# A change to a kernel

A Trainium2 kernel in Tile. Each change is traced through the code before it is run; then its result is given, and at the end why.

## The inputs

From the reference program:

~~~python
D_MODEL = 1024
BATCH = 1
SEQ = 256
DEPTH = 1
DEC_BATCH = 1
DEC_SEQ = 32
PAST_LEN = 256
CHUNK = 64
A_HEADS = 4
A_HEAD_DIM = 256
A_WIDTH = A_HEADS * A_HEAD_DIM
B_HEADS = 8
B_HEAD_DIM = 128
B_WIDTH = B_HEADS * B_HEAD_DIM
IDX_HEADS = 8
IDX_DIM = 64
TOPK_MAX = 256
Q_BLOCK = 16
N_BUCKETS = 32
MAX_DISTANCE = 128
LN_EPS = 1e-5
HEAD_NORM_EPS = 1e-6
DN_ALPHA = (2 * DEPTH) ** 0.25
DN_BETA = (8 * DEPTH) ** -0.25
COL_SIZES = (A_WIDTH, A_WIDTH, A_WIDTH, A_WIDTH, A_WIDTH, A_HEADS, A_HEADS,
             B_WIDTH, B_WIDTH, B_WIDTH, B_WIDTH, IDX_HEADS * IDX_DIM, IDX_DIM, IDX_HEADS,
             D_MODEL, D_MODEL)
IN_COLS = sum(COL_SIZES)
kernel_name = 'hybrid_mlstm_dsa_stream_step'
_drawn_inputs = setup_inputs
def setup_inputs(seed: int = 0) -> dict:
    key = jax.random.key(seed)
    ks = jax.random.split(key, 20)
    nrm = lambda i, shape: jax.random.normal(ks[i], shape, jnp.float32)
    return {
        'x_prompt': nrm(0, (BATCH, SEQ, D_MODEL)),
        'x_sample': nrm(1, (DEC_BATCH, DEC_SEQ, D_MODEL)),
        'cache_k': nrm(2, (DEC_BATCH, PAST_LEN, B_HEADS, B_HEAD_DIM)),
        'cache_v': nrm(3, (DEC_BATCH, PAST_LEN, B_HEADS, B_HEAD_DIM)),
        'cache_idx_k': nrm(4, (DEC_BATCH, PAST_LEN, IDX_DIM)),
        'state_C': nrm(5, (DEC_BATCH, A_HEADS, A_HEAD_DIM, A_HEAD_DIM)) * 0.1,
        'state_n': nrm(6, (DEC_BATCH, A_HEADS, A_HEAD_DIM)) * 0.5,
        'state_m': nrm(7, (DEC_BATCH, A_HEADS)),
        'w_in': nrm(8, (D_MODEL, IN_COLS)) * (D_MODEL ** -0.5),
        'b_gates': jnp.concatenate([0.1 * nrm(9, (A_HEADS,)),
                                    jnp.linspace(3.0, 6.0, A_HEADS, dtype=jnp.float32) + 0.01 * nrm(10, (A_HEADS,))]),
        'a_norm_g': 1.0 + 0.01 * nrm(11, (A_WIDTH,)),
        'w_out_a': nrm(12, (A_WIDTH, D_MODEL)) * (A_WIDTH ** -0.5) * DN_BETA,
        'w_out_b': nrm(13, (B_WIDTH, D_MODEL)) * (B_WIDTH ** -0.5) * DN_BETA,
        'w_o': nrm(14, (D_MODEL, D_MODEL)) * (D_MODEL ** -0.5) * DN_BETA,
        'rel_bias': 0.2 * nrm(15, (N_BUCKETS, B_HEADS)),
        'ln_g': 1.0 + 0.01 * nrm(16, (D_MODEL,)),
        'ln_b': 0.01 * nrm(17, (D_MODEL,)),
    }
def setup_inputs(seed=0):
    import zlib
    import numpy as np
    out = dict(_drawn_inputs(seed))
    spreads = {}
    factors = {'cache_k': 4.35,
     'cache_v': 3.473,
     'cache_idx_k': 3.929,
     'a_norm_g': 8.0,
     'w_out_b': 2.891,
     'rel_bias': 8.0,
     'ln_g': 5.714,
     'ln_b': 5.743}
    for name, (base, spread) in spreads.items():
        noise = np.random.default_rng([zlib.crc32(name.encode()), seed]).standard_normal(out[name].shape)
        drawn = base * np.exp(spread * noise) if base else spread * noise
        out[name] = __import__('jax').numpy.asarray(drawn.astype(out[name].dtype))
    for name, factor in factors.items():
        out[name] = (out[name] * factor).astype(out[name].dtype)
    return out
~~~

## The kernel

This version passes the check below. Parts that the changes do not touch are left out, as marked.

~~~python
from collections import defaultdict
from contextlib import ExitStack
import numpy as np
import concourse.bass as bass
import concourse.tile as tile
from concourse import mybir
from concourse._compat import with_exitstack
F32 = mybir.dt.float32
F32R = mybir.dt.float32r
BF = mybir.dt.bfloat16
AF = mybir.ActivationFunctionType
OP = mybir.AluOpType
AX = mybir.AxisListType
PSUM = bass.MemoryType.PSUM
DRAM = bass.MemoryType.DRAM
D = 1024
TP = 256
TS = 32
T = TP + TS
KT = D // 128
AH, AD = 4, 256
BH, BD = 8, 128
IH, ID = 8, 64
CHUNK = 64
WARM = 20
FILL = 3
MID = 4
RAMP = 3
CALM = 8
PAST = 256
ALPHA = 2.0 ** 0.25
LN_EPS = 1e-5
HEAD_EPS = 1e-6
NREL = 576
REL0 = 287
MASK = -1e30
NOT_ADMISSIBLE = -3.0e38
TAKEN = -3.39e38
TAKEN_LIMIT = -3.2e38
SIZES = [("qa", 1024), ("ka", 1024), ("va", 1024), ("oa", 1024), ("za", 1024), ("ia", 4), ("fa", 4),
         ("qb", 1024), ("kb", 1024), ("vb", 1024), ("zb", 1024), ("qi", 512), ("ki", 64), ("wi", 8),
         ("ga", 1024), ("gb", 1024)]
START = {}
# ... lines 44 to 47 left out
def tile_order():
    order = [("sm", 0)] + [("qi", j) for j in range(4)]
    for h in range(BH):
        order += [("qb", h), ("kb", h), ("vb", h)]
    for h in range(AH):
        for n in ("qa", "ka", "va"):
            order += [(n, 2 * h), (n, 2 * h + 1)]
    order += [("zb", j) for j in range(8)]
    for h in range(AH):
        for j in (2 * h, 2 * h + 1):
            order += [("oa", j), ("za", j)]
    for j in range(8):
        order += [("gb", j), ("wb", j)]
    for j in range(8):
        order += [("ga", j), ("wa", j)]
    order += [("wo", j) for j in range(6)] + [("wn", 0), ("wn", 1)]
    return order
ORDER = tile_order()
NT = len(ORDER)
POS = {t: i for i, t in enumerate(ORDER)}
def ap_of(t, offset, dims):
    return bass.AP(tensor=t.tensor, offset=t.offset + offset, ap=dims)
@with_exitstack
def body(ctx, tc, a, o):
    nc = tc.nc
    pe, act, dve, pool, sp = nc.tensor, nc.scalar, nc.vector, nc.gpsimd, nc.sync
    P = ctx.enter_context(tc.tile_pool(name="keep", bufs=1))
    ps = ctx.enter_context(tc.tile_pool(name="ps", bufs=1, space=PSUM))
    dr = ctx.enter_context(tc.tile_pool(name="dr", bufs=1, space=DRAM))
    ctx.enter_context(tc.manual_schedule())
    def sb(name, shape, dt=F32, tag=None, bufs=1):
        return P.tile(shape, dt, name=name, tag=tag or name, bufs=bufs)
    def bank(name, n=512):
        return ps.tile([128, 512], F32, name=name, tag="side", bufs=6)
    jobs = defaultdict(list)
    procs = []
    def at(slot, fn, *args):
        jobs[slot].append((fn, args))
    def start(slot, gen):
        at(slot, procs.append, gen)
    store, lazy = {}, {}
    stage = {}
    split = {}
    high = set()
    loaded = set()
    def parts(t):
        n = (4, 2, 2)[t] if t < 3 else 1
        f = KT * 128 // n
        return [slice(c * f, (c + 1) * f) for c in range(n)]
    def load_tile(t):
        if t >= NT or t in loaded:
            return
        loaded.add(t)
        stage[t] = sb(f"wst{t}", [128, KT * 128], tag="wst", bufs=4)
        for s in parts(t):
            load_part(t, s)
    def load_part(t, s):
        sp.dma_start(stage[t][:, s], a["w"][:, t, s])
    def split_hi(t, part=None):
        if t >= NT or t in high:
            return
        load_tile(t)
        if t not in split:
            split[t] = (sb(f"wh{t}", [128, KT * 128], F32R, tag="wh", bufs=4),
                        sb(f"wl{t}", [128, KT * 128], F32R, tag="wl", bufs=4))
        for s in parts(t) if part is None else [part]:
            act.copy(split[t][0][:, s], stage[t][:, s])
        if part is None:
            high.add(t)
    def split_lo(t, part=None):
        if t >= NT:
            return
        wh, wl = split[t]
        for s in parts(t) if part is None else [part]:
            dve.tensor_tensor(wl[:, s], stage[t][:, s], wh[:, s].bitcast(F32), OP.subtract)
    xst = sb("xst", [128, KT, T], tag="a4")
    xh = sb("xh", [128, KT, T], F32R)
    xl = sb("xl", [128, KT, T], F32R)
    warm = sb("warm", [128, 256], BF)
    pool.memset(warm, 0.0)
    wp = bank("warm_p")
    def keep_warm(n):
        for _ in range(n):
            pe.matmul(wp[:, :256], lhsT=warm[:, :128], rhs=warm, start=True, stop=True)
    keep_warm(WARM)
    early = sb("early", [128, 2064], tag="v1l")
    sel = early[:4, 0:512].rearrange("p (h c) -> p h c", h=4)
    bms = early[:, 512:1088].rearrange("p (g t) -> p g t", g=2)
    kiT = early[:, 1088:1376]
    cki = early[:, 1376:1632]
    early2 = sb("early2", [128, 2 * NREL], tag="vaT")
    oneh = early2[:32, 0:NREL]
    rtab = early2[:8, NREL:]
    stage[0] = sb("wst0", [128, KT * 128], tag="wst", bufs=4)
    loaded.add(0)
    for c in range(4):
        s = slice(2 * c, 2 * c + 2)
        sp.dma_start(xst[:, s], a["x"][:, s])
        load_part(0, parts(0)[c])
    load_tile(1)
    relb = sb("relb", [32, 8])
    sp.dma_start(relb, a["rel_bias"])
    sp.dma_start(oneh, a["onehot"])
    cst = sb("cst", [128, 192])
    sp.dma_start(cst, a["cst"])
    ident, smask, stack = cst[:, 0:128], cst[:, 128:160], cst[:, 160:192]
    small = sb("small", [4, 3])
    sp.dma_start(small, a["small"])
    load_tile(2)
    sp.dma_start(sel, a["sel"])
    for c in range(2):
        sp.dma_start(cki[64 * c:64 * c + 64], a["cache_idx_k"])
    load_tile(3)
    ang = sb("ang", [128, 8])
    sp.dma_start(ang, a["a_norm_g"])
    for c in range(4):
        s = slice(2 * c, 2 * c + 2)
        act.copy(xh[:, s], xst[:, s])
        f = parts(0)[c]
        split_hi(0, f)
        split_lo(0, f)
        dve.tensor_tensor(xl[:, s], xst[:, s], xh[:, s].bitcast(F32), OP.subtract)
    split_hi(1)
    split_lo(1)
    def bias_table():
        r = rtab
        scr = dr.tile([8, 128, 384], F32, name="rscr")
        scs = dr.tile([8, TS, 320], F32, name="rscs")
        pa = bank("rb0")
        pe.matmul(pa[:8, :512], lhsT=relb, rhs=oneh[:, :512], start=True, stop=True)
        pb = bank("rb1")
        pe.matmul(pb[:8, :64], lhsT=relb, rhs=oneh[:, 512:], start=True, stop=True)
        act.copy(r[:, :512], pa[:8, :512])
        act.copy(r[:, 512:], pb[:8, :64])
        while cur[0] < 8:
            yield
        sp.dma_start(scr, r[:, None, REL0 - 255:REL0 + 129].to_broadcast([8, 128, 384]))
        sp.dma_start(scs, r[:, None, 0:320].to_broadcast([8, TS, 320]))
        yield
        yield
        bm = sb("bm", [128, 8, 384], tag="a5")
        store["bm"] = bm
        sp.dma_start(bm[:, :, 0:256], ap_of(scr, 127, [[383, 128], [128 * 384, 8], [1, 256]]))
        for i in range(4):
            sp.dma_start(bms[32 * i:32 * i + 32],
                         ap_of(scs, i * TS * 320 + 31, [[319, TS], [4 * TS * 320, 2], [1, T]]))
        yield
        pool.tensor_copy(bm[:, :, 256:384], bm[:, :, 128:256])
# ... lines 196 to 201 left out
    wms = sb("wms", [128, TS])
    ums = sb("ums", [4, TS])
    us = sb("us", [64, TP], F32R, tag="kw", bufs=2)
    sels = sb("sels", [64, 4, 128], F32R, tag="kw", bufs=2)
    def selectors():
        pool.memset(us.bitcast(F32), 0.0)
        pool.memset(sels.bitcast(F32), 0.0)
        for c in (0, 32):
            act.copy(sels[c:c + 4], sel)
    at(6, selectors)
    decb = sb("decb", [128, 4])
    qscale = sb("qscale", [128, 4, TS])
# ... lines 214 to 244 left out
    def gates():
        ig, z = store["ig"], store["z"]
        t = [store["gt"][:, 2 + i] for i in range(4)]
        ones = store["gt"][:, 6]
# ... lines 249 to 252 left out
        yield
        dve.tensor_scalar(t[0], t[1], 2.0, None, op0=OP.add)
        yield
        dve.reciprocal(t[0], t[0])
# ... lines 257 to 259 left out
        dve.tensor_mul(t[1], t[0], t[0])
        dve.tensor_scalar(t[2], t[1], 1.0 / 17.0, None, op0=OP.mult)
        for k in range(7, 0, -1):
            dve.scalar_tensor_tensor(t[2], t[2], 1.0 / (2 * k + 1), t[1], op0=OP.add, op1=OP.mult)
# ... lines 264 to 266 left out
        yield
        dve.tensor_scalar(t[0], z, 0.0, None, op0=OP.min)
        lf = t[1]
        dve.scalar_tensor_tensor(lf, t[2], -2.0, t[0], op0=OP.mult, op1=OP.add)
        yield
        b, m = t[0], t[2]
        dve.tensor_tensor_scan(b[:, :TP], ones[:, :TP], lf[:, :TP], 0.0, op0=OP.mult, op1=OP.add)
        dve.tensor_tensor_scan(b[:, TP:], ones[:, TP:], lf[:, TP:], 0.0, op0=OP.mult, op1=OP.add)
        yield
        dve.tensor_tensor_scan(m[:, :TP], lf[:, :TP], ig[:, :TP], 0.0, op0=OP.add, op1=OP.max)
# ... lines 277 to 279 left out
        dve.tensor_sub(u, b, m)
        dve.tensor_sub(g, ig, b)
        dve.tensor_scalar(ums, u[:, TP:], small[:, 2:3], None, op0=OP.add)
        m_out = sb("m_out", [4, 2])
        dve.tensor_copy(m_out[:, 0:1], m[:, TP - 1:TP])
        dve.tensor_copy(m_out[:, 1:2], m[:, T - 1:T])
        at(cur[0] + 3, lambda: sp.dma_start(o["m"], m_out))
        yield
        emn = sb("emn", [4, T], tag="sg", bufs=3)
        wst = sb("wsr", [4, T], tag="sg", bufs=3)
        act.activation(emn, m, AF.Exp, scale=-1.0)
        act.activation(wst[:, :TP], g[:, :TP], AF.Exp, bias=u[:, TP - 1:TP])
        act.activation(wst[:, TP:], g[:, TP:], AF.Exp, bias=u[:, T - 1:T])
        dec = sb("dec", [4, 1])
        act.activation(dec, ums[:, TS - 1:TS], AF.Exp)
        dg = sb("dg", [4, 4])
        dve.tensor_scalar(dg, ident[:4, :4], dec, None, op0=OP.mult)
        yield
        yield
        p = bank("gn_p")
        for q, src in enumerate((g, emn, wst)):
            for bl in range(2):
                c = (bl * 3 + q) * 4
                pe.transpose(p[:, c:c + 4], src[:, 128 * bl:128 * bl + 128], ident[:4, :4])
            c = (2 * 3 + q) * 4
            pe.transpose(p[:TS, c:c + 4], src[:, TP:T], ident[:4, :4])
        dve.tensor_copy(gnat, p[:, 0:24].rearrange("p (a b c) -> p a b c", a=2, b=3))
        for h in range(AH):
            dve.tensor_copy(gns[32 * h:32 * h + 32], p[:TS, 24 + h:36:4])
        yield
        pb = bank("dec_p")
        pe.matmul(pb[:, 0:4], lhsT=ones[:, :128], rhs=dg, start=True, stop=True)
        for h in range(AH):
            pe.matmul(pb[:, 4 + 32 * h:36 + 32 * h], lhsT=sel[:, h], rhs=ums, start=True, stop=True)
        dve.tensor_copy(decb, pb[:, 0:4])
        act.activation(qscale, pb[:, 4:132].rearrange("p (h t) -> p h t", h=4), AF.Exp)
        yield
        act.copy(us[0:4], u[:, :TP])
        dve.tensor_tensor(us[32:36], u[:, :TP], us[0:4].bitcast(F32), OP.subtract)
        w = bank("wsp")
        for h in range(AH):
            pe.matmul(w[32 * h:32 * h + 32, 0:TS], lhsT=sel[:, h, 0:TS], rhs=u[:, TP:T], start=True, stop=True)
        dve.tensor_tensor(wms, w[:, 0:TS], smask, OP.add)
        yield
        act.activation(wms, wms, AF.Exp, bias=gns[:, 0:1])
        for h in range(AH):
            w = bank(f"w{h}")
            pe.matmul(w[:, 0:256], lhsT=sels[:, h], rhs=us, start=True, stop=True)
            act.activation(wmat[:, h, 0:256], w[:, 0:256], AF.Exp, bias=gnat[:, 0, 0, h:h + 1])
            act.activation(wmat[:, h, 256:384], w[:, 128:256], AF.Exp, bias=gnat[:, 1, 0, h:h + 1])
# ... lines 330 to 332 left out
            yield
    qst = sb("qst", [128, IH, TP], F32R, tag="cv")
    qis = sb("qis", [128, 4, TS])
    kih = sb("kih", [128, TP], F32R, tag="hn", bufs=2)
    kil = sb("kil", [128, TP], F32R, tag="hn", bufs=2)
    def evac_qi(j, p):
        act.copy(qis[:, j], p[:, TP:T])
        half = (slice(0, 64), slice(64, 128))
        for e in range(2):
            act.copy(qst[half[e], 2 * j + e], p[half[e], :TP])
        for e in range(2):
            own, other, h = half[e], half[1 - e], 2 * j + e
            dve.tensor_tensor(qst[other, h], p[own, :TP], qst[own, h].bitcast(F32), OP.subtract)
    def index():
        acc = sb("acc", [128, 384], tag="sw", bufs=2)
        accs = sb("accs", [TS, T], tag="sw", bufs=2)
        srel = [sb(f"srel{i}", [128, T], tag="ba", bufs=2) for i in range(2)]
        for par in range(2):
            q = bank(f"ixs{par}")
            base = 64 * par
            for i in range(4):
                h = 2 * i + par
                lhs = qis[base:base + 64, i]
                pe.matmul(q[32 * i:32 * i + 32, 0:256], lhsT=lhs, rhs=cki[base:base + 64], start=True, stop=True)
                pe.matmul(q[32 * i:32 * i + 32, 256:T], lhsT=lhs, rhs=kiT[base:base + 64, TP:T], start=True, stop=True)
            dve.tensor_scalar(srel[par], q[:, :T], 0.0, ws[:, par:par + 1], op0=OP.max, op1=OP.mult)
# ... lines 359 to 386 left out
        for r in range(9):
            if r % 2:
                yield
            for i, (w, rows) in enumerate(((acc[:, 256:384], 128), (acc[:, 0:256], 128), (accs, TS))):
                if r == 8 and i < 2:
                    continue
# ... lines 393 to 395 left out
            yield
        bm = store["bm"]
        mk = sb("mk", [128, 384], tag="lg", bufs=3)
        mks = srel[0]
# ... lines 400 to 403 left out
        for h in range(0, 8, 2):
            dve.tensor_tensor(bm[:, h:h + 2], bm[:, h:h + 2], mk[:, None, :].to_broadcast([128, 2, 384]), OP.add)
            if h % 4 == 0:
                yield
        dve.tensor_tensor(bms, bms, mks[:, None, :].to_broadcast([128, 2, T]), OP.add)
        store["masked"] = True
    qbT = sb("qbT", [128, 8, T], tag="a1")
    kbT = sb("kbT", [128, 8, T], tag="a2")
    vn = sb("vn", [128, 3, D], tag="a6")
    cv = sb("cv", [128, 2, D], tag="cv")
    obT = qbT
    def load_cache_k():
        lazy["ckT"] = sb("ckT", [128, 8, PAST], tag="a4")
        sp.dma_start(lazy["ckT"], a["cache_k"])
    at(18, load_cache_k)
    at(22, lambda: sp.dma_start(cv, a["cache_v"]))
    scale = float(np.float32(BD ** -0.5))
    def vb_natural(h, vt):
        p = bank(f"vbn{h}")
        for b in range(2):
            pe.transpose(p[:, 128 * b:128 * b + 128], vt[:, 128 * b:128 * b + 128], ident)
        pe.transpose(p[:TS, 256:384], vt[:, TP:T], ident)
        c = slice(128 * h, 128 * h + 128)
        act.copy(vn[:, 0:2, c], p[:, 0:256].rearrange("p (b c) -> p b c", b=2))
        act.copy(vn[:TS, 2, c], p[:TS, 256:384])
    psT = {}
    def attn_sample(g):
        while "masked" not in store:
            yield
        q = bank(f"as{g}")
        for i in range(4):
            h = 4 * g + i
            pe.matmul(q[32 * i:32 * i + 32, 0:256], lhsT=qbT[:, h, TP:T], rhs=lazy["ckT"][:, h], start=True, stop=True)
            pe.matmul(q[32 * i:32 * i + 32, 256:T], lhsT=qbT[:, h, TP:T], rhs=kbT[:, h, TP:T], start=True, stop=True)
        lg = sb(f"lgs{g}", [128, 384], tag="lg", bufs=3)[:, :T]
        st = sb(f"sts{g}", [128, 4], tag="st", bufs=3)
        dve.scalar_tensor_tensor(lg, q[:, :T], scale, bms[:, g], op0=OP.mult, op1=OP.add)
        dve.tensor_reduce(st[:, 0:1], lg, axis=AX.X, op=OP.max, negate=True)
        act.activation(lg, lg, AF.Exp, bias=st[:, 0:1], accum_out=st[:, 2:3])
        dve.reciprocal(st[:, 1:2], st[:, 2:3])
        dve.tensor_scalar(lg, lg, st[:, 1:2], None, op0=OP.mult)
        yield
        yield
        p = bank(f"aspt{g}")
        for b in range(2):
            pe.transpose(p[:, 128 * b:128 * b + 128], lg[:, 128 * b:128 * b + 128], ident)
        pe.transpose(p[:TS, 256:384], lg[:, 256:T], ident)
        pt = sb(f"pst{g}", [128, 384], tag="kw", bufs=2)
        act.copy(pt[:, 0:256], p[:, 0:256])
        act.copy(pt[:TS, 256:384], p[:TS, 256:384])
        psT[g] = pt
    def attn(h):
        while "masked" not in store or h // 4 not in psT:
            yield
        bm = store["bm"]
        q = bank(f"al{h}")
        pe.matmul(q[:, 256:384], lhsT=qbT[:, h, 0:128], rhs=kbT[:, h, 0:128], start=True, stop=True)
        pe.matmul(q[:, 0:256], lhsT=qbT[:, h, 128:256], rhs=kbT[:, h, 0:256], start=True, stop=True)
        lg = sb(f"lg{h}", [128, 384], tag="lg", bufs=3)
        st = sb(f"st{h}", [128, 8], tag="st", bufs=3)
        dve.scalar_tensor_tensor(lg, q[:, :384], scale, bm[:, h], op0=OP.mult, op1=OP.add)
        parts = (slice(0, 256), slice(256, 384))
        for i, s in enumerate(parts):
            dve.tensor_reduce(st[:, i:i + 1], lg[:, s], axis=AX.X, op=OP.max, negate=True)
        yield
        for i, s in enumerate(parts):
            act.activation(lg[:, s], lg[:, s], AF.Exp, bias=st[:, i:i + 1], accum_out=st[:, 4 + i:5 + i])
        yield
        dve.reciprocal(st[:, 2:4], st[:, 4:6])
        for i, s in enumerate(parts):
            dve.tensor_scalar(lg[:, s], lg[:, s], st[:, 2 + i:3 + i], None, op0=OP.mult)
        yield
        p = bank(f"apt{h}")
        for i, c in enumerate((256, 0, 128)):
            pe.transpose(p[:, 128 * i:128 * i + 128], lg[:, c:c + 128], ident)
        pt = sb(f"pt{h}", [128, 384], tag="sw", bufs=2)
        act.copy(pt, p[:, :384])
        yield
        c = slice(128 * h, 128 * h + 128)
        q = bank(f"av{h}")
        pe.matmul(q[:, 0:256], lhsT=vn[:, 0, c], rhs=pt[:, 0:256], start=True, stop=False)
        pe.matmul(q[:, 128:256], lhsT=vn[:, 1, c], rhs=pt[:, 256:384], start=False, stop=True)
        i = 32 * (h % 4)
        pt = psT[h // 4]
        pe.matmul(q[:, 256:T], lhsT=cv[:, 0, c], rhs=pt[:, i:i + 32], start=True, stop=False)
        pe.matmul(q[:, 256:T], lhsT=cv[:, 1, c], rhs=pt[:, 128 + i:160 + i], start=False, stop=False)
        pe.matmul(q[:, 256:T], lhsT=vn[:TS, 2, c], rhs=pt[:TS, 256 + i:288 + i], start=False, stop=True)
        act.copy(obT[:, h], q[:, :T])
    qaT = sb("qaT", [128, 8, T], tag="a3")
    kaT = sb("kaT", [128, 8, T])
    def load_states():
        lazy["stC"] = sb("stC", [128, 4, 2, 257])
        sp.dma_start(lazy["stC"], a["state_C"])
    def load_state():
        lazy["v1h"] = sb("v1h", [128, AH, 2, 258], F32R, tag="cv")
        lazy["v1l"] = sb("v1l", [128, AH, 2, 258], F32R, tag="v1l")
        pool.memset(lazy["v1h"][:, :, :, 256:258].bitcast(F32), 1.0)
        pool.memset(lazy["v1l"][:, :, :, 256:258].bitcast(F32), 0.0)
    at(POS["zb", 7], load_state)
    at(POS["qa", 6], load_states)
    def mlstm(h):
        GT = lazy["GT"]
        s = bank(f"s{h}")
        for c, n, l, r in ((0, 256, slice(0, 128), slice(0, 256)), (256, 128, slice(128, 256), slice(128, 256))):
            for kd in range(2):
                pe.matmul(s[:, c:c + n], lhsT=kaT[:, 2 * h + kd, l], rhs=qaT[:, 2 * h + kd, r],
                          start=(kd == 0), stop=(kd == 1))
        sw = sb(f"sw{h}", [128, 384], tag="sw", bufs=2)
        dve.tensor_tensor(sw, s[:, 0:384], wmat[:, h], OP.mult)
        yield
        swh = sb(f"swh{h}", [128, 384], F32R, tag="lg", bufs=3)
        swl = sb(f"swl{h}", [128, 384], F32R, tag="lg", bufs=3)
        act.copy(swh, sw)
        dve.tensor_tensor(swl, sw, swh.bitcast(F32), OP.subtract)
        v1h, v1l = lazy["v1h"][:, h], lazy["v1l"][:, h]
        p = bank(f"vt{h}")
        for kd in range(2):
            for b in range(2):
                pe.transpose(p[:, 256 * b + 128 * kd:256 * b + 128 * kd + 128],
                             lazy["vaT"][:, 2 * h + kd, 128 * b:128 * b + 128], ident)
        pv = p.rearrange("p (b c) -> p b c", b=2)
        act.copy(v1h[:, :, 0:256], pv)
        dve.tensor_tensor(v1l[:, :, 0:256], pv, v1h[:, :, 0:256].bitcast(F32), OP.subtract)
        yield
        yield
        num = [bank(f"n{h}{b}") for b in range(2)]
        for lb, c, sb_ in ((0, 0, 0), (1, 128, 0), (1, 256, 1)):
            first, last = sb_ == 0, sb_ == lb
            c = slice(c, c + 128)
            pe.matmul(num[lb][:, :258], lhsT=swh[:, c], rhs=v1h[:, sb_], start=first, stop=False)
            pe.matmul(num[lb][:, :258], lhsT=swh[:, c], rhs=v1l[:, sb_], start=False, stop=False)
            pe.matmul(num[lb][:, :258], lhsT=swl[:, c], rhs=v1h[:, sb_], start=False, stop=last)
        hn = yield from head_norm(h, num, gnat[:, :, 1, h], tag="hn", bufs=2)
        yield
        while "state_done" not in store or cur[0] <= POS["za", 2 * h + 1] + 1:
            yield
        bah, bal = branch_a()
        ba = []
        for vb in range(2):
            p = bank(f"ht{h}{vb}")
            c = slice(128 * vb, 128 * vb + 128)
            for b in range(2):
                pe.transpose(p[:, 128 * b:128 * b + 128], hn[:, b, c], ident)
            ba.append(sb(f"ba{h}{vb}", [128, TP], tag="ba", bufs=2))
            dve.tensor_tensor(ba[vb], p[:, :TP], GT[:, 2 * h + vb, :TP], OP.mult)
        yield
        for vb in range(2):
            j = 2 * h + vb
            act.copy(bah[:, j, :TP], ba[vb])
            dve.tensor_tensor(bal[:, j, :TP], ba[vb], bah[:, j, :TP].bitcast(F32), OP.subtract)
    def k_weighted(h):
# ... lines 555 to 559 left out
        for kd in range(2):
# ... lines 561 to 573 left out
        for kd in range(2):
# ... lines 575 to 581 left out
    def branch_a():
        if "bah" not in lazy:
            lazy["bah"] = sb("bah", [128, 8, T], F32R, tag="a1")
            lazy["bal"] = sb("bal", [128, 8, T], F32R, tag="a6")
        return lazy["bah"], lazy["bal"]
    def head_norm(h, num, emn, **kw):
        n = len(num)
        bs = sb(f"bs{h}", [128, n, 6], tag="bs", bufs=2)
        ag = sb(f"ag{h}", [128, n, 2], tag="ag", bufs=2)
        dd = sb(f"dd{h}", [128, n, 2], tag="dd", bufs=2)
        hn = sb(f"hn{h}", [128, n, 256], **kw)
# ... lines 593 to 604 left out
        for b in range(n):
            act.activation(hn[:, b], num[b][:, 0:256], AF.Identity, bias=dd[:, b, 0:1], scale=dd[:, b, 1:2])
        return hn
    def mlstm_sample():
        stC = lazy["stC"]
        q3 = qaT[:, :, TP:T]
        s = bank("ss")
        for h in range(AH):
            for kd in range(2):
                pe.matmul(s[32 * h:32 * h + 32, 0:TS], lhsT=kaT[:, 2 * h + kd, TP:T], rhs=q3[:, 2 * h + kd],
                          start=(kd == 0), stop=(kd == 1))
        tails = [sb(f"tail{i}", [128, 2, 4, TS], tag="ba", bufs=2) for i in range(2)]
        for kd in range(2):
            pool.tensor_copy(tails[0][:, kd], lazy["vaT"][:, kd:8:2, TP:T])
            pool.tensor_copy(tails[1][:, kd], kaT[:, kd:8:2, TP:T])
        sw = sb("sws", [128, 128], tag="sw", bufs=2)
        dve.memset(sw, 0.0)
        for h in range(AH):
            r = slice(32 * h, 32 * h + 32)
            dve.tensor_tensor(sw[r, r], s[r, 0:TS], wms[r], OP.mult)
        qs = sb("qs", [128, 8, TS])
        for h in range(AH):
            dve.tensor_tensor(qs[:, 2 * h:2 * h + 2], q3[:, 2 * h:2 * h + 2],
                              qscale[:, h:h + 1, :].to_broadcast([128, 2, TS]), OP.mult)
        yield
        p = bank("vks")
        v1 = sb("v1s", [128, 258])
        dve.memset(v1[:, 256:258], 1.0)
        for kd in range(2):
            for i, src in enumerate(tails):
                c = 256 * i + 128 * kd
                pe.transpose(p[:, c:c + 128], src[:, kd].rearrange("p h t -> p (h t)"), ident)
        act.copy(v1[:, 0:256], p[:, 0:256])
        kw = sb("kws", [128, 258], tag="sw", bufs=2)
        dve.tensor_scalar(kw[:, 0:256], p[:, 256:512], gns[:, 2:3], None, op0=OP.mult)
        yield
        stk = sb("stk", [96, 2, AH, 258], F32R, tag="a6")
        cst_k, cst_v = stk[:, 0, :, 0:256], stk[:, 1]
        hi = [sb(f"hi{i}", [128, 258], F32R, tag="kw", bufs=2) for i in range(2)]
        for i, (src, n) in enumerate(((kw, 256), (v1, 258))):
            act.copy(hi[i][:, :n], src[:, :n])
            for h in range(AH):
                r = slice(32 * h, 32 * h + 32)
                dst = stk[:, i, h, :n]
                lo, hh = ((64, (0, 32)), (32, (0, 64)))[i]
                dve.tensor_tensor(dst[lo:lo + 32], src[r, :n], hi[i][r, :n].bitcast(F32), OP.subtract)
                for c in hh:
                    act.copy(dst[c:c + 32], src[r, :n])
                if h % 2:
                    yield
        num = bank("ns")
        pe.matmul(num[:, :257], lhsT=sw, rhs=v1[:, :257], start=True, stop=False)
        for kd in range(2):
            for h in range(AH):
                pe.matmul(num[32 * h:32 * h + 32, :257], lhsT=qs[:, 2 * h + kd], rhs=stC[:, h, kd],
                          start=False, stop=(kd == 1))
        hn = yield from head_norm("s", [num], gns[:, 1:2])
        yield
        for h in range(AH):
            k, v = cst_k[:, h], cst_v[:, h]
            for kd in range(2):
                p = bank(f"cs{h}{kd}")
                pe.matmul(p[:, :258], lhsT=k[:, 128 * kd:128 * kd + 128], rhs=v, start=True, stop=True)
                dve.scalar_tensor_tensor(stC[:, h, kd], stC[:, h, kd], decb[:, h:h + 1], p[:, :257],
                                         op0=OP.mult, op1=OP.add)
            yield
        store["state_done"] = True
        at(cur[0] + 2, lambda: sp.dma_start(o["C_sample"], stC))
        while cur[0] <= POS["za", 7] + 1:
            yield
        GT = lazy["GT"]
        bah, bal = branch_a()
        p = bank("hts")
        for vb in range(2):
            pe.transpose(p[:, 128 * vb:128 * vb + 128], hn[:, 0, 128 * vb:128 * vb + 128], ident)
        ba = sb("bas", [128, 2, 4, TS], tag="ba", bufs=2)
        for vb in range(2):
            dve.tensor_tensor(ba[:, vb], p[:, 128 * vb:128 * vb + 128].rearrange("p (h t) -> p h t", h=4),
                              GT[:, vb:8:2, TP:T], OP.mult)
        yield
        for vb in range(2):
            act.copy(bah[:, vb:8:2, TP:T], ba[:, vb])
            dve.tensor_tensor(bal[:, vb:8:2, TP:T], ba[:, vb], bah[:, vb:8:2, TP:T].bitcast(F32), OP.subtract)
    mhalf = sb("mhalf", [128, 3])
    mone = sb("mone", [128, 1])
    at(20, lambda: dve.memset(mhalf, -0.5))
    at(20, lambda: dve.memset(mone, -1.0))
    tmp_sig = {}
    def halves(hi, lo, j, v):
        act.copy(lazy[hi][:, j], v)
        dve.tensor_tensor(lazy[lo][:, j], v, lazy[hi][:, j].bitcast(F32), OP.subtract)
    def evac(t, p):
        n, j = ORDER[t]
        q = p[:, :T]
        if n == "sm":
            evac_small(p)
        elif n == "qi":
            evac_qi(j, p)
        elif n == "qb":
            act.copy(qbT[:, j], q)
        elif n == "kb":
            act.copy(kbT[:, j], q)
            if j == BH - 1:
                at(t + 3, lambda: sp.dma_start(o["k"], kbT))
        elif n == "vb":
            vt = sb(f"vt_{j}", [128, T], tag="sg", bufs=3)
            act.copy(vt, q)
            at(t + 1, vb_natural, j, vt)
            if j == BH - 1:
                at(t + 5, lambda: sp.dma_start(o["v"][0:TP].rearrange("(b p) c -> p b c", p=128), vn[:, 0:2]))
                at(t + 5, lambda: sp.dma_start(o["v"][TP:T], vn[:TS, 2]))
        elif n == "qa":
            act.copy(qaT[:, j], q)
        elif n == "ka":
            act.mul(kaT[:, j], q, AD ** -0.5)
        elif n == "va":
            if j == 0:
                lazy["vaT"] = sb("vaT", [128, 8, T], tag="vaT")
            act.copy(lazy["vaT"][:, j], q)
        elif n == "zb":
            if j == 0:
                lazy["bbh"] = sb("bbh", [128, 8, T], F32R, tag="a4")
                lazy["bbl"] = sb("bbl", [128, 8, T], F32R, tag="a2")
            sg = sb(f"sg{t}", [128, T], tag="sg", bufs=3)
            act.activation(sg, q, AF.Sigmoid)
            dve.tensor_tensor(sg, q, sg, OP.mult)
            dve.tensor_tensor(sg, sg, obT[:, j], OP.mult)
            at(t + 2, halves, "bbh", "bbl", j, sg)
        elif n == "oa":
            if j == 0:
                lazy["GT"] = sb("GT", [128, 8, T], tag="a5")
            act.activation(lazy["GT"][:, j], q, AF.Sigmoid)
        elif n == "za":
            sg = sb(f"sg{t}", [128, T], tag="sg", bufs=3)
            act.activation(sg, q, AF.Sigmoid)
# ... lines 740 to 761 left out
    def moving(n):
        if n == "wb":
            return lazy["bbh"], lazy["bbl"]
        if n == "wa":
            return lazy["bah"], lazy["bal"]
        if n == "wo":
            return lazy["mxh"], lazy["mxl"]
        return xh, xl
    def product(t, side):
        n, j = ORDER[t]
        h, l = moving(n)
        wh, wl = split.pop(t)
        p = ps.tile([128, 512], F32, name=f"pj{t}", tag="proj", bufs=2)
# ... lines 775 to 784 left out
    def load_tail():
        lazy["xn"] = sb("xn", [128, 2, D], tag="vaT")
        sq = sb("sq", [128, 6, 256], tag="stC")
        lazy["zs"], lazy["gs"], lazy["bs"] = (sq[:, i] for i in range(3))
        lazy["xs"] = xs = sq[:, 3:6].rearrange("p a b -> p (a b)")
        lazy["bst"] = sb("bst", [128, 2, 7, 6], tag="sg", bufs=3)
        lazy["bss"] = sb("bss", [128, 5, 6])
        sp.dma_start(lazy["xn"], a["x_nat"][0:TP].rearrange("(b p) c -> p b c", p=128))
        sp.dma_start(xs[0:TS], a["x_nat"][TP:T, 0:768])
        sp.dma_start(xs[96:128, 0:256], a["x_nat"][TP:T, 768:1024])
    def load_affine():
        lazy["z"] = sb("z_", [128, 2, D], tag="xl")
        gb = sb("lngb", [128, 2, D], tag="xh")
        lazy["g"], lazy["b"] = gb[:, 0], gb[:, 1]
        for n, src in (("g", "ln_g"), ("b", "ln_b")):
            sp.dma_start(lazy[n], ap_of(a[src], 0, [[0, 128], [1, D]]))
            for q in range(4):
                sp.dma_start(lazy[n + "s"][32 * q:32 * q + 32], ap_of(a[src], 256 * q, [[0, 32], [1, 256]]))
    at(POS["ga", 3], load_tail)
    at(POS["wo", 0], load_affine)
    def residual_sample(q, c, x, p):
        r = slice(32 * q, 32 * q + 32)
        zs, bss = lazy["zs"], lazy["bss"]
        dve.scalar_tensor_tensor(zs[r, c], x, ALPHA, p, op0=OP.mult, op1=OP.add)
        if c.stop == 256:
            dve.bn_stats(bss[r, 4 if q < 3 else 3], zs[r])
            if q < 3:
                dve.tensor_copy(bss[96:128, q], bss[r, 4])
    def y_natural(j, yt):
        p = bank(f"y{j}")
        c = slice(128 * j, 128 * j + 128)
        for b in range(2):
            pe.transpose(p[:, 128 * b:128 * b + 128], yt[:, 128 * b:128 * b + 128], ident)
        pe.transpose(p[:TS, 256:384], yt[:, TP:T], ident)
        z, bst = lazy["z"], lazy["bst"]
        residual_sample(j // 2, slice(128 * (j % 2), 128 * (j % 2) + 128), lazy["xs"][:TS, c], p[:TS, 256:384])
        dve.scalar_tensor_tensor(z[:, :, c], lazy["xn"][:, :, c], ALPHA,
                                 p[:, 0:256].rearrange("p (b c) -> p b c", b=2), op0=OP.mult, op1=OP.add)
        for b in range(2):
            dve.bn_stats(bst[:, b, j], z[:, b, c])
    def last_columns(b):
        p = ps.tile([128, 512], F32, name=f"pn{b}", tag="proj", bufs=2)
# ... lines 827 to 837 left out
    def inverse_deviation(b, r, records):
        mv = sb(f"mv{b}", [128, 2])
        rs = sb(f"rs{b}", [128, 1])
        dve.bn_aggr(mv[r], records)
        dve.tensor_scalar(mv[r, 1:2], mv[r, 1:2], LN_EPS, None, op0=OP.add)
        pool.tensor_tensor(rs[r], mv[r, 1:2], mhalf[r, 0:1], OP.pow)
        return mv, rs
    def finish():
        z, zs, bst, bss = lazy["z"], lazy["zs"], lazy["bst"], lazy["bss"]
        g, be = lazy["g"], lazy["b"]
        def prompt(b):
            p = last_columns(b)
            c = slice(768, 1024)
            dve.scalar_tensor_tensor(z[:, b, c], lazy["xn"][:, b, c], ALPHA, p[:, :256], op0=OP.mult, op1=OP.add)
            dve.bn_stats(bst[:, b, 6], z[:, b, c])
            mv, rs = inverse_deviation(b, slice(0, 128), bst[:, b].rearrange("p a b -> p (a b)"))
            dve.scalar_tensor_tensor(z[:, b], z[:, b], mv[:, 0:1], g, op0=OP.subtract, op1=OP.mult)
            return rs
        def scaled(b, rs):
            for c in (slice(0, 512), slice(512, 1024)):
                dve.scalar_tensor_tensor(z[:, b, c], z[:, b, c], rs, be[:, c], op0=OP.mult, op1=OP.add)
        def put(b, c):
            c = slice(512 * c, 512 * c + 512)
            sp.dma_start(o["y"][128 * b:128 * b + 128, c], z[:, b, c])
        def state(h):
            state_prompt(h)
            sp.dma_start(o["C_prompt"][:, h], lazy["oc"][:, h])
# ... lines 865 to 868 left out
        p = last_columns(2)
        r = slice(96, 128)
        residual_sample(3, slice(0, 256), lazy["xs"][r, 0:256], p[r, :256])
        mv, rs = inverse_deviation(2, r, bss[r, 0:4].rearrange("p a b -> p (a b)"))
        nr = sb("nr", [128, 2])
# ... lines 874 to 882 left out
        scaled(1, rs)
        pool.tensor_mul(zs, zs, lazy["gs"])
        pool.tensor_add(zs, zs, lazy["bs"])
        put(1, 0)
        state(2)
        put(1, 1)
        sp.dma_start(ap_of(o["y"], TP * D, [[256, 4], [D, TS], [1, 256]]), zs)
        state(3)
    start(POS["qi", 3] + 2, index())
    s0 = POS["vb", 7] + 4
    start(s0 - 2, attn_sample(0))
    start(s0 + 9, attn_sample(1))
    for h in range(BH):
        start(s0 + 2 + (5 * h) // 2, attn(h))
    for h in range(AH):
        start(POS["za", 2 * h + 1] - 2, mlstm(h))
    start(POS["zb", 4], mlstm_sample())
    for h in range(AH):
        at(POS["wo", 1] + h, k_weighted, h)
    cur = [0]
    def side():
        for fn, args in jobs.pop(cur[0], []):
            fn(*args)
        for g in list(procs):
            if next(g, StopIteration) is StopIteration:
                procs.remove(g)
    prev = None
    for t in range(NT - 2):
        cur[0] = t
        for i in range(4, t + 7):
            load_tile(i)
        if prev is not None and t < CALM:
            evac(t - 1, prev)
        if t >= RAMP:
            split_hi(t + 3)
            split_lo(t + 2)
        if t >= CALM:
            evac(t - 1, prev)
        prev = product(t, side)
        if t < RAMP:
            split_hi(t + 2)
            split_lo(t + 2)
            if t == RAMP - 1:
                split_hi(t + 3)
    cur[0] = NT - 2
    evac(NT - 3, prev)
    finish()
    assert not procs and not jobs, (procs, jobs)
def constants():
    cst = np.zeros((128, 192), np.float32)
# ... lines 933 to 935 left out
    cst[:, 128:160] = np.tile(np.where(s > l, MASK, 0.0)[:TS, :TS], (4, 1))
    cst[i, 160 + i % 32] = 1.0
    sel = np.zeros((4, 4, 128), np.float32)
    for h in range(4):
        sel[h, h] = 1.0
    rel = np.arange(NREL) - REL0
    n = np.abs(rel)
# ... lines 943 to 966 left out
def kernel(x_prompt, x_sample, cache_k, cache_v, cache_idx_k, state_C, state_n, state_m,
# ... lines 968 to 973 left out
    cst, sel, onehot = constants()
# ... lines 975 to 996 left out
    for name, v in ins.items():
        arrays["in_" + name] = v
        a[name] = nc.dram_tensor("in_" + name, v.shape, mybir.dt.from_np(v.dtype), kind="ExternalInput").ap()
    for name, shape in outs.items():
        o[name] = nc.dram_tensor("out_" + name, shape, F32, kind="ExternalOutput").ap()
# ... lines 1002 to 1016 left out
~~~

## The check

Each version is built for the chip and then run in the instruction-level simulator with its race detector on. The run must end, and the outputs must be finite and agree with the reference within bounds. A version can fail by a data race, a semaphore race, a deadlock, NaN or inf, wrong values, a read of memory that it has not written, or a refusal by the build. The simulator fills memory that was never written with NaN and refuses most reads of bytes that still belong to an earlier tile. Tile gives a tile its slot at its first write; tiles of one tag take their slots in the order in which the code first writes them, while other ready work may be reordered; a deadlock over slots is found when the kernel is built.

## Change 1, to the kernel above

~~~diff
--- before.py
+++ after.py
@@ -22,8 +22,8 @@
 BH, BD = 8, 128
 IH, ID = 8, 64
 CHUNK = 64
-WARM = 20
-FILL = 3
+WARM = 16
+FILL = 1
 MID = 4
 RAMP = 3
 CALM = 8
@@ -91,9 +91,8 @@
     high = set()
     loaded = set()
     def parts(t):
-        n = (4, 2, 2)[t] if t < 3 else 1
-        f = KT * 128 // n
-        return [slice(c * f, (c + 1) * f) for c in range(n)]
+        edges = ((0, 2, 5, 8), (0, 4, 8), (0, 4, 8))[t] if t < 3 else (0, 8)
+        return [slice(128 * p, 128 * q) for p, q in zip(edges, edges[1:])]
     def load_tile(t):
         if t >= NT or t in loaded:
             return
@@ -140,10 +139,11 @@
     rtab = early2[:8, NREL:]
     stage[0] = sb("wst0", [128, KT * 128], tag="wst", bufs=4)
     loaded.add(0)
-    for c in range(4):
-        s = slice(2 * c, 2 * c + 2)
+    xparts = [slice(p, q) for p, q in ((0, 2), (2, 4), (4, 6), (6, 7), (7, 8))]
+    for c, s in enumerate(xparts):
         sp.dma_start(xst[:, s], a["x"][:, s])
-        load_part(0, parts(0)[c])
+        if c < 3:
+            load_part(0, parts(0)[c])
     load_tile(1)
     relb = sb("relb", [32, 8])
     sp.dma_start(relb, a["rel_bias"])
@@ -160,13 +160,13 @@
     load_tile(3)
     ang = sb("ang", [128, 8])
     sp.dma_start(ang, a["a_norm_g"])
-    for c in range(4):
-        s = slice(2 * c, 2 * c + 2)
+    for c, s in enumerate(xparts):
         act.copy(xh[:, s], xst[:, s])
-        f = parts(0)[c]
-        split_hi(0, f)
-        split_lo(0, f)
         dve.tensor_tensor(xl[:, s], xst[:, s], xh[:, s].bitcast(F32), OP.subtract)
+        if c < 3:
+            f = parts(0)[c]
+            split_hi(0, f)
+            split_lo(0, f)
     split_hi(1)
     split_lo(1)
     def bias_table():
@@ -292,8 +292,10 @@
         act.activation(wst[:, TP:], g[:, TP:], AF.Exp, bias=u[:, T - 1:T])
         dec = sb("dec", [4, 1])
         act.activation(dec, ums[:, TS - 1:TS], AF.Exp)
-        dg = sb("dg", [4, 4])
-        dve.tensor_scalar(dg, ident[:4, :4], dec, None, op0=OP.mult)
+        dg = sb("dg", [4, 132])
+        dve.tensor_scalar(dg[:, 0:4], ident[:4, :4], dec, None, op0=OP.mult)
+        dve.tensor_tensor(dg[:, 4:132].rearrange("p (h t) -> p h t", h=4), ums[:, None, :].to_broadcast([4, 4, TS]),
+                          ident[:4, 0:4, None].to_broadcast([4, 4, TS]), OP.mult)
         yield
         yield
         p = bank("gn_p")
@@ -308,9 +310,7 @@
             dve.tensor_copy(gns[32 * h:32 * h + 32], p[:TS, 24 + h:36:4])
         yield
         pb = bank("dec_p")
-        pe.matmul(pb[:, 0:4], lhsT=ones[:, :128], rhs=dg, start=True, stop=True)
-        for h in range(AH):
-            pe.matmul(pb[:, 4 + 32 * h:36 + 32 * h], lhsT=sel[:, h], rhs=ums, start=True, stop=True)
+        pe.matmul(pb[:, 0:132], lhsT=ones[:, :128], rhs=dg, start=True, stop=True)
         dve.tensor_copy(decb, pb[:, 0:4])
         act.activation(qscale, pb[:, 4:132].rearrange("p (h t) -> p h t", h=4), AF.Exp)
         yield
@@ -426,7 +426,15 @@
         c = slice(128 * h, 128 * h + 128)
         act.copy(vn[:, 0:2, c], p[:, 0:256].rearrange("p (b c) -> p b c", b=2))
         act.copy(vn[:TS, 2, c], p[:TS, 256:384])
-    psT = {}
+    def two_parts(name, src, hi_tag, lo_tag, bufs=1):
+        hi, lo = (sb(f"{name}{n}", list(src.shape), F32R, tag=t, bufs=bufs) for n, t in (("h", hi_tag), ("l", lo_tag)))
+        act.copy(hi, src)
+        dve.tensor_tensor(lo, src, hi.bitcast(F32), OP.subtract)
+        return hi, lo
+    def three(out, lh, ll, rh, rl, first=True, last=True):
+        pe.matmul(out, lhsT=lh, rhs=rh, start=first, stop=False)
+        pe.matmul(out, lhsT=lh, rhs=rl, start=False, stop=False)
+        pe.matmul(out, lhsT=ll, rhs=rh, start=False, stop=last)
     def attn_sample(g):
         while "masked" not in store:
             yield
@@ -451,14 +459,30 @@
         pt = sb(f"pst{g}", [128, 384], tag="kw", bufs=2)
         act.copy(pt[:, 0:256], p[:, 0:256])
         act.copy(pt[:TS, 256:384], p[:TS, 256:384])
-        psT[g] = pt
+        yield
+        q = bank(f"os{g}")
+        for b in range(3):
+            for i in range(4):
+                c = slice(128 * (4 * g + i), 128 * (4 * g + i) + 128)
+                n = TS if b == 2 else 128
+                pe.matmul(q[32 * i:32 * i + 32, 0:128], lhsT=pt[:n, 128 * b + 32 * i:128 * b + 32 * i + 32],
+                          rhs=cv[:, b, c] if b < 2 else vn[:n, 2, c], start=(b == 0), stop=(b == 2))
+        on = sb(f"on{g}", [128, 128], tag="ba", bufs=2)
+        act.copy(on, q[:, 0:128])
+        yield
+        p = bank(f"ost{g}")
+        pe.transpose(p[:, 0:128], on, ident)
+        act.copy(obT[:, 4 * g:4 * g + 4, TP:T], p[:, 0:128].rearrange("p (h t) -> p h t", h=4))
     def attn(h):
-        while "masked" not in store or h // 4 not in psT:
+        while "masked" not in store:
             yield
         bm = store["bm"]
+        qh, ql = two_parts(f"q{h}", qbT[:, h, 128:256], "qph", "qpl")
+        kh, kl = two_parts(f"k{h}", kbT[:, h, 0:256], "kph", "kpl")
+        yield
         q = bank(f"al{h}")
         pe.matmul(q[:, 256:384], lhsT=qbT[:, h, 0:128], rhs=kbT[:, h, 0:128], start=True, stop=True)
-        pe.matmul(q[:, 0:256], lhsT=qbT[:, h, 128:256], rhs=kbT[:, h, 0:256], start=True, stop=True)
+        three(q[:, 0:256], qh, ql, kh, kl)
         lg = sb(f"lg{h}", [128, 384], tag="lg", bufs=3)
         st = sb(f"st{h}", [128, 8], tag="st", bufs=3)
         dve.scalar_tensor_tensor(lg, q[:, :384], scale, bm[:, h], op0=OP.mult, op1=OP.add)
@@ -473,22 +497,21 @@
         for i, s in enumerate(parts):
             dve.tensor_scalar(lg[:, s], lg[:, s], st[:, 2 + i:3 + i], None, op0=OP.mult)
         yield
+        vh, vl = two_parts(f"v{h}", vn[:, 0, 128 * h:128 * h + 128], "vph", "vpl")
         p = bank(f"apt{h}")
         for i, c in enumerate((256, 0, 128)):
             pe.transpose(p[:, 128 * i:128 * i + 128], lg[:, c:c + 128], ident)
-        pt = sb(f"pt{h}", [128, 384], tag="sw", bufs=2)
-        act.copy(pt, p[:, :384])
+        pt = sb(f"pt{h}", [128, 128], tag="sw", bufs=2)
+        ph, pl = (sb(f"pt{n}{h}", [128, 256], F32R, tag="hn", bufs=2) for n in "hl")
+        act.copy(ph, p[:, 0:256])
+        act.copy(pt, p[:, 256:384])
+        dve.tensor_tensor(pl, p[:, 0:256], ph.bitcast(F32), OP.subtract)
         yield
         c = slice(128 * h, 128 * h + 128)
         q = bank(f"av{h}")
-        pe.matmul(q[:, 0:256], lhsT=vn[:, 0, c], rhs=pt[:, 0:256], start=True, stop=False)
-        pe.matmul(q[:, 128:256], lhsT=vn[:, 1, c], rhs=pt[:, 256:384], start=False, stop=True)
-        i = 32 * (h % 4)
-        pt = psT[h // 4]
-        pe.matmul(q[:, 256:T], lhsT=cv[:, 0, c], rhs=pt[:, i:i + 32], start=True, stop=False)
-        pe.matmul(q[:, 256:T], lhsT=cv[:, 1, c], rhs=pt[:, 128 + i:160 + i], start=False, stop=False)
-        pe.matmul(q[:, 256:T], lhsT=vn[:TS, 2, c], rhs=pt[:TS, 256 + i:288 + i], start=False, stop=True)
-        act.copy(obT[:, h], q[:, :T])
+        three(q[:, 0:256], vh, vl, ph, pl, last=False)
+        pe.matmul(q[:, 128:256], lhsT=vn[:, 1, c], rhs=pt, start=False, stop=True)
+        act.copy(obT[:, h, 0:TP], q[:, 0:TP])
     qaT = sb("qaT", [128, 8, T], tag="a3")
     kaT = sb("kaT", [128, 8, T])
     def load_states():
@@ -502,12 +525,18 @@
     at(POS["zb", 7], load_state)
     at(POS["qa", 6], load_states)
     def mlstm(h):
+        d = slice(2 * h, 2 * h + 2)
+        qh, ql = two_parts(f"qa{h}", qaT[:, d, 0:256], "kw", "kw", 2)
+        kh, kl = two_parts(f"ka{h}", kaT[:, d, 0:128], "kph", "kpl")
+        yield
+        yield
         GT = lazy["GT"]
         s = bank(f"s{h}")
-        for c, n, l, r in ((0, 256, slice(0, 128), slice(0, 256)), (256, 128, slice(128, 256), slice(128, 256))):
-            for kd in range(2):
-                pe.matmul(s[:, c:c + n], lhsT=kaT[:, 2 * h + kd, l], rhs=qaT[:, 2 * h + kd, r],
-                          start=(kd == 0), stop=(kd == 1))
+        for kd in range(2):
+            three(s[:, 0:256], kh[:, kd], kl[:, kd], qh[:, kd], ql[:, kd], kd == 0, kd == 1)
+        for kd in range(2):
+            pe.matmul(s[:, 256:384], lhsT=kaT[:, 2 * h + kd, 128:256], rhs=qaT[:, 2 * h + kd, 128:256],
+                      start=(kd == 0), stop=(kd == 1))
         sw = sb(f"sw{h}", [128, 384], tag="sw", bufs=2)
         dve.tensor_tensor(sw, s[:, 0:384], wmat[:, h], OP.mult)
         yield
@@ -640,7 +669,7 @@
         yield
         stk = sb("stk", [96, 2, AH, 258], F32R, tag="a6")
         cst_k, cst_v = stk[:, 0, :, 0:256], stk[:, 1]
-        hi = [sb(f"hi{i}", [128, 258], F32R, tag="kw", bufs=2) for i in range(2)]
+        hi = [sb(f"hi{i}", [128, 258], F32R, tag="hn", bufs=2) for i in range(2)]
         for i, (src, n) in enumerate(((kw, 256), (v1, 258))):
             act.copy(hi[i][:, :n], src[:, :n])
             for h in range(AH):
@@ -709,7 +738,7 @@
         elif n == "vb":
             vt = sb(f"vt_{j}", [128, T], tag="sg", bufs=3)
             act.copy(vt, q)
-            at(t + 1, vb_natural, j, vt)
+            at(t + 2, vb_natural, j, vt)
             if j == BH - 1:
                 at(t + 5, lambda: sp.dma_start(o["v"][0:TP].rearrange("(b p) c -> p b c", p=128), vn[:, 0:2]))
                 at(t + 5, lambda: sp.dma_start(o["v"][TP:T], vn[:TS, 2]))
@@ -895,8 +924,8 @@
     for h in range(BH):
         start(s0 + 2 + (5 * h) // 2, attn(h))
     for h in range(AH):
-        start(POS["za", 2 * h + 1] - 2, mlstm(h))
-    start(POS["zb", 4], mlstm_sample())
+        start(POS["za", 2 * h + 1] - 4, mlstm(h))
+    start(POS["zb", 2], mlstm_sample())
     for h in range(AH):
         at(POS["wo", 1] + h, k_weighted, h)
     cur = [0]
~~~

### Trace

1. Hunks in order.
 - WARM and FILL shrink (dummy matmuls on the `warm_p` bank).
 - `parts` gives tile 0 edges 0,2,5,8; x loads go by `xparts`, and split order changes.
 - `dg` grows to [4,132], and one matmul replaces five in `dec_p`.
 - New helpers `two_parts` and `three`; `psT` goes.
 - `attn_sample` finishes the sample output itself (banks `os`, `ost`; tile `on`, tag "ba").
 - `attn` splits q, k, v and the probabilities (new tags qph, qpl, kph, kpl, vph, vpl with bufs 1; `ph`, `pl` in "hn").
 - `mlstm` splits qa into "kw" and ka into "kph"/"kpl".
 - The sample's `hi` moves from "kw" to "hn".
 - `vb_natural` runs one slot later, `mlstm` starts two earlier, `mlstm_sample` two earlier.

2. Does every byte of x and tile 0 get loaded and split? The x pieces are 0-2, 2-4, 4-6, 6-7, 7-8, all eight. Tile 0's pieces are columns 0-256, 256-640, 640-1024, loaded for c = 0,1,2 and split for the same c. Tiles 1 and 2 keep two halves and the rest one slice. Coverage is complete. `product` is partly left out, so its use of the pieces is not judged.

3. `dec_p`: `dg[:, 4+32h+t]` on row k is `ums[k,t]` times ident[k,h]. With `ones` as lhsT the sum over the four rows is `ums[h,t]`, which the `sel` matmuls gave. Both writes to `dg` precede the matmul and cover 4 + 128 = 132 columns; `ums` was written earlier in `gates`. Both inputs start at partition 0. Values are equal, zeros multiplying finite numbers.

4. Tile positions: sm 0, qi 1-4, qb/kb/vb 5-28, qa/ka/va 29-52, zb 53-60, oa0 61, za0 62, oa1 63, za1 64. So `s0` = 28+4 = 32. `side` steps each process once per call; one call per product is taken, since the body of `product` is left out.

5. `vb_natural` at t+2: `vt` is written in slot t+1 and read in t+2; the next `vt` comes three slots later, so with emn and wsr at most three "sg" tiles live. Head 7 is in `vn` at slot 30; the v output DMA is at 33. Order holds.

6. Sample attention, g=0: starts 30 and, if "masked" is set by then, logits 30, transposes 32, `os0` 33, `ost0` 34. g=1: 41, 43, 44, 45. In `os`, lhsT is `pt[:n, 128b+32i : +32]` (keys by time), rhs keys by 128 dims, output rows 32i. `start` at b=0 clears per bank and quadrant, as the Trainium skill's PSUM page states for `first_mm`, so four interleaved groups in four quadrants do not clear one another. All row tiles start at row 0, and matmuls complete in program order. `on` holds 32i+t on partitions, all 128 written; its transpose gives dims by (h,t), which matches the copy into `obT[:, 4g:4g+4, TP:T]`. For b=2 only 32 rows of `pt` and `vn` are read, the rows written.

7. `obT = qbT`: does the new write hit unread q? The sample columns of heads 4g..4g+3 are read only by `as{g}`, before it. `attn(h)` writes `obT[:, h, 0:TP]` after its own reads of that range. The zb evacuation needs sample columns of head 0 at slot 54 and head 4 at 58, after `ost0` and `ost1`. No clobber.

8. `attn(h)` for h=0, 3, 7 starts at 34, 41, 51. Segments are: split, logits, exp, scaling, transpose, `av`. Head 7 ends at 56; its `obT` is needed by evac at 61. Head 6 starts at 49 and ends at 54, needed at 60.

9. Could bufs=1 tags lock? `kh` of head h is written at the start slot and read one slot later; the next head starts 2 or 3 slots later. `vh` is written at +4, read at +5; the next write is at +6 or later. They are free in program order, provided "masked" is set before the starts bunch up. Were it later than about slot 36, two heads would split in the same slot and the single slot would be claimed before its reader. The printed yields of `index` from slot 6 are few, but lines 359-386 are left out, so this cannot be counted to the end.

10. PSUM groups. `al`: the first group 256:384 is complete before `three` starts at 0:256. `av`: `three` starts over 0:256 and the following matmul adds on 128:256 with bits set. `s{h}`: start only at kd=0's first matmul, stop at kd=1's last, then 256:384 begins its own group after the first is finished. Operand shapes: `kh[:, kd]` is [128,128], `qh[:, kd]` [128,256]; `ph` is [128,256] and `vh` [128,128]. Block order (256,0,128) puts key block 0 for both query blocks into `ph` and key block 1 into `pt`, matching the old use. F32R pieces are written by ScalarE or VectorE copies and subtracts, legal for those engines. The dropped low-by-low product is tiny.

11. Tag "lg", three slots: logits live from start+1 to start+4. At slot 42 lg2 (40-43), lgs1 (41-43) and lg3 are live, exactly three. Head 1's last read is at 40, ahead of lg2 because that process is earlier in the list. It fits.

12. `stk` shares "a6" with `vn`. The sample mLSTM starts at 55, so `stk` is first written in its third segment, slot 57. The last read of `vn` is `av7` at 56. One slot of margin, not inverted.

13. "sw": at 55 `attn(7)` writes pt7 before the later process writes sws; at 56 `av7` reads pt7 before kws is written. Two slots suffice. "ba": on1 is finished by 45, tails come at 55. "cv": last read 44, `v1h` at 60. "a2": kbT last read at 52, bbl first written at 55.

14. "hn" with `hi`: a cycle is conceivable, as hn0 is held until "state_done". But `hi[0]` is written at 57 and `hi[1]` at 59, with last reads at 58 and 60, while `mlstm(0)` runs `s0` at 62 and writes hn0 later. pth7 and ptl7 are released at 56. Thus no cycle. "kw": qa pairs are written at 60, 64, 68, 72 and read two slots later; pst1 is done at 44. `lazy["GT"]` is fetched at 62, just after evac of oa0 in that slot.

15. Space: six tags add 2x512 + 2x1024 + 2x512 = 4096 bytes, and dg about 512. Printed and inferred tiles sum as follows: wst/wh/wl 49152; eight 9216 tiles 73728; v1l, a5, a6, cv, stC 49312; kw, hn, sw, ba, lg, sg 21632; wmat 6144; medium tiles about 5408; small ones about 1920 with the larger dg; then 4096 new. That is 211392 of about 212992. Some tiles (wmat's shape, gt, index scratch, mxh, oc) are in left-out lines, so the total cannot be closed.

16. Weighing: no printed line yields a fault. Leftover risks are the space total, then bunched starts if "masked" is late. The riskiest new access is `stk` claiming `vn`'s slot at 57, closed by `start(POS["zb", 2], mlstm_sample())` with two yields before `stk`, after `av7` at 56. The forecast is a pass.

Verdict before the run: it passes the check (chance of passing: 77 in 100).

### Result

The version passed the check.

## Why change 1 passed

A near version deadlocked:

~~~text
DeadlockException: Deadlock detected!
Tile wst68_3077 (needed by I-3078, InstDMACopy from kernel.py::105) is waiting for a slot of tag 'wst' of pool 'keep' (bufs=4); all of that tag's slots are held by wst64_2884, wst65_2931, wst66_2978, wst67_3025.
Tile qa0l_3058 (needed by I-3060, InstTensorTensor from kernel.py::433) is waiting for a slot of tag 'kw' of pool 'keep' (bufs=2); all of that tag's slots are held by hi1_2958, qa0h_3057.
Tile wh66_3131 (needed by I-3133, InstTensorCopy from kernel.py::114) is waiting for a slot of tag 'wh' of pool 'keep' (bufs=4); all of that tag's slots are held by wh62_2933, wh63_2980, wh64_3027, wh65_3079.
[cut]
~~~

From that version to this one (the hunks that bear on the fault; 11 others are left out):

~~~diff
--- before.py
+++ after.py
@@ -662,5 +670,5 @@
         stk = sb("stk", [96, 2, AH, 258], F32R, tag="a6")
         cst_k, cst_v = stk[:, 0, :, 0:256], stk[:, 1]
-        hi = [sb(f"hi{i}", [128, 258], F32R, tag="kw", bufs=2) for i in range(2)]
+        hi = [sb(f"hi{i}", [128, 258], F32R, tag="hn", bufs=2) for i in range(2)]
         for i, (src, n) in enumerate(((kw, 256), (v1, 258))):
             act.copy(hi[i][:, :n], src[:, :n])
@@ -917,6 +925,6 @@
         start(s0 + 2 + (5 * h) // 2, attn(h))
     for h in range(AH):
-        start(POS["za", 2 * h + 1] - 3, mlstm(h))
-    start(POS["zb", 4], mlstm_sample())
+        start(POS["za", 2 * h + 1] - 4, mlstm(h))
+    start(POS["zb", 2], mlstm_sample())
     for h in range(AH):
         at(POS["wo", 1] + h, k_weighted, h)
~~~

The easiest place to break is tag "kw" with its two slots. `two_parts(f"qa{h}", qaT[:, d, 0:256], "kw", "kw", 2)` now needs both. In the near version the sample's `hi` pair sat there too.

There `start(POS["zb", 4], mlstm_sample())` begins at 57, so `hi[1]` is written at 61 and its last two heads are read at 62. `start(POS["za", 2 * h + 1] - 3, mlstm(h))` begins head 0 at 61, after the sample's step. `qa0h` takes the slot freed by `hi[0]`; `qa0l` needs that of `hi[1]`, whose remaining `dve.tensor_tensor` reads come later in the code on the same engine. The message agrees: qa0l_3058, needed by I-3060 (InstTensorTensor), waits while hi1_2958 and qa0h_3057 hold the tag. The wst and wh waits are likely its consequence.

Here `tag="hn"` removes the sharing, and the starts (55 and 60) put the last `hi[1]` read at 60, ahead of head 0's split. The tag line alone appears to suffice (not run). In "hn", `attn(7)` is done at 56, before `hi[0]` at 57, and `hn0` comes after 60.

The rule, from the stated behaviour of Tile and the message: under `tc.manual_schedule()`, a slot must not be wanted by code placed, on the same engine, before its holder's last reader. The build stopped, so nothing reached a chip.

The trace in hindsight. The forecast was right. Step 14 decided it: it put the `hi` reads at 58 and 60, the qa splits at 60, 64, 68 and 72, and the last "kw" use of `pst1` at 44; all recount correctly. It did not say that the qa pair would have met `hi` in "kw", and step 16 called `stk` at 57 the riskiest access instead. That margin after `av7` at 56 is real.

Step 9 rested on left-out lines of `index`, and step 15's total, 211392, on tiles partly inferred. The pass settles both doubts for the build: the tiles fit, and the bufs=1 tags do not lock.

To carry over. When a generator takes over every slot of a tag, list the tag's other tiles and find, slot by slot and in process order, whether the last read of each stands before the new first write.
